# A change to a kernel

A Trainium2 kernel in Tile. Each change is traced through the code before it is run; then its result is given, and at the end why.

## The inputs

From the reference program:

~~~python
D_MODEL = 1024
BATCH = 1
SEQ = 512
DEPTH = 2
N_HEADS_A = 4
HEAD_DIM_A = 128
WIDTH_A = N_HEADS_A * HEAD_DIM_A
CONV_A = 4
CHUNK = 64
SSM_WIDTH = 512
SSM_GROUP = 16
N_GROUPS = SSM_WIDTH // SSM_GROUP
SSM_STATE = 64
D_IN_AB = 4 * WIDTH_A + 2 * N_HEADS_A + SSM_WIDTH
D_MIX_AB = WIDTH_A + SSM_WIDTH
POOL_WINDOWS = (2, 4, 8, 16)
POOL_GROUP = D_MODEL // len(POOL_WINDOWS)
MEM_LEN = 256
N_HEADS_X = 4
HEAD_DIM_X = D_MODEL // N_HEADS_X
D_FF = 2816
CONV_FFN = 3
RMS_EPS = 1e-6
N_EVEN = (DEPTH + 1) // 2
N_ODD = DEPTH // 2
kernel_name = "hybrid_deltanet_s5_pool_decoder"
~~~

The reference program's inputs, by name, type and shape:

~~~text
x: float32 [1, 512, 1024]
mem: float32 [1, 256, 1024]
norm_mix_g: float32 [2, 1024]
norm_xa_g: float32 [2, 1024]
norm_ffn_g: float32 [2, 1024]
norm_mem_g: float32 [1024]
norm_final_g: float32 [1024]
w_in_ab: float32 [1, 1024, 2568]
conv_qkv_a: float32 [1, 4, 1536]
a_log_a: float32 [1, 4]
dt_bias_a: float32 [1, 4]
onorm_g_a: float32 [1, 128]
ssm_lambda_re: float32 [1, 32, 64]
ssm_lambda_im: float32 [1, 32, 64]
ssm_b_re: float32 [1, 32, 64, 16]
ssm_b_im: float32 [1, 32, 64, 16]
ssm_c_re: float32 [1, 32, 16, 64]
ssm_c_im: float32 [1, 32, 16, 64]
ssm_d: float32 [1, 32, 16]
ssm_log_dt: float32 [1, 32]
w_glu_b: float32 [1, 512, 512]
b_glu_b: float32 [1, 512]
w_out_ab: float32 [1, 1024, 1024]
pool_w: float32 [1, 4, 256, 256]
pool_scale: float32 [1, 1024]
xa_wq: float32 [2, 1024, 1024]
xa_wkv: float32 [2, 1024, 2048]
xa_wo: float32 [2, 1024, 1024]
ffn_w_up: float32 [2, 1024, 5632]
ffn_conv: float32 [2, 3, 5632]
ffn_w_down: float32 [2, 2816, 1024]
~~~

## The kernel

This version passes the check below. Parts that the changes do not touch are left out, as marked.

~~~python
import math
from contextlib import ExitStack
from itertools import chain
import numpy as np
import concourse.bass as bass
import concourse.bacc as bacc
import concourse.tile as tile
from concourse import mybir
from concourse.bass_utils import run_bass_kernel_spmd
from concourse.masks import make_identity
F32 = mybir.dt.float32
F32R = mybir.dt.float32r
I32 = mybir.dt.int32
AF = mybir.ActivationFunctionType
ALU = mybir.AluOpType
AX = mybir.AxisListType
T = 512
D = 1024
KT = D // 128
MEM = 256
DFF = 2816
FT = DFF // 128
GROUPS = ((0, 8), (8, 16), (16, 22))
WINDOWS = (2, 4, 8, 16)
EPS = 1e-6
SMALL = {}
_c = 0
for _n, _w in (
    ("g_mix", 16), ("g_xa", 16), ("g_ffn", 16), ("g_mem", 8), ("g_final", 8),
    ("conv", 48), ("ffn_conv", 2 * 2 * FT * 3), ("pool_scale", 8),
    ("onorm", 1), ("b_glu", 4), ("ssm_d", 16), ("a_log", 4), ("dt_bias", 4),
    ("lam_re", 16), ("lam_im", 16), ("log_dt", 16),
):
    SMALL[_n] = (_c, _w)
    _c += _w
NSMALL = _c
MIX = """
k0 k3 ba rs k1 rb bt k2 kc1 kc2 su3 su0 kc0 kc3 qp3 qc3 sk0 sk1 sk2 sk3 ssk gc eg vp1 vc1 rg su1 sw0 rk dec1 dec0 kh1
sw1 vp3 vc3 kh2 st0 sd0 dec3 dec2 kh0 su2 am2 am0 am1 kh3 sc0 vt3 am3 i i i i i i vp0 vc0 st1 sd1 vp2 vc2 sc1 i sy0 i
i i i i gp1 ga1 gp3 ga3 i sw2 i gp2 ga2 qp1 qc1 i i i i vt1 qp2 qc2 qp0 qc0 gp0 ga0 i ea0 sy1 i vt2 i qk1 qs1 qr1 i
st2 sd2 i i qk0 qs0 qr0 i ea1 i i i i i i i i i i ea2 ea3 i mem qk2 qs2 qr2 kt2 eb2 qk3 qs3 qr3 ya0 ya1 B ya3 B eb3
sc2 ya2 eb1 eb0 sw3 xa0 xa3 xa2 B xa1 yb0 yb3 yb2 yb1 B kt1 xb0 vt0 kt0 B xb2 B W2 sy2 xb1 xb3 B kt3 B B U0 U2 U1 B U3
W1 W0 B cs0 W3 co0 cw1 B co1 B B cs1 B B cw2 st3 sd3 cs2 B cw3 sc3 co3 co2 B B ld so B sy3 B B rr B B yo2 B B B B yo3
yo1 gu0 B yo0 gu1 gu2 B gu3 B B
""".split()
POOL = (5, 6, 9, 10, 12, 13, 14, 15, 20, 21, 22, 23, 24, 27, 28, 29, 36)
class Net:
    def __init__(self, tc, A, ctx):
        self.tc, self.nc, self.A = tc, tc.nc, A
        nc = self.nc
        P = lambda name, bufs, **k: ctx.enter_context(tc.tile_pool(name=name, bufs=bufs, **k))
        self.cp = P("cp", 1)
        self.wp = P("wp", 1)
        self.wx = None
        self.ap_ = P("ap", 56)
        self.sc = None
        self.tp = P("tp", 8)
        self.zp = P("zp", 4)
        self.rp = P("rp", 2)
        self.dp = P("dp", 4, space=bass.MemoryType.DRAM)
        self.n = 0
        self.units = []
        self.pool_units = ()
        self.area = None
        self.tset = "n"
        self.prepped = {}
        self.loaded = {}
        self.ui = 0
        self.small = self.cp.tile([128, NSMALL], F32, name="small")
        o, w = SMALL["g_mix"]
        nc.scalar.dma_start(self.small[:, o : o + w], A["small"][:, o : o + w])
        self.ident = self.cp.tile([128, 128], F32, name="ident")
        make_identity(nc, self.ident)
        self.ones = self.cp.tile([128, 128], F32, name="ones")
        nc.gpsimd.memset(self.ones, 1.0)
    def behind(self, ins, gate):
        self.tc.add_manual_dep(ins.ins, gate.ins.name, mybir.DependencyInfo(mybir.DependencyClass.NoSync, mybir.DependencyReason.DATA), reason="order")
    def sm(self, name, i=0, n=1):
        o, w = SMALL[name]
        return self.small[:, o + i : o + i + n]
    def nm(self, s):
        self.n += 1
        return f"{s}_{self.n}"
    def t(self, dt=F32, s="t", shape=(128, T)):
        return self.ap_.tile(list(shape), dt, tag="a", name=self.nm(s))
    def tiny(self, n, s="y", dt=F32):
        return self.tp.tile([128, n], dt, tag=f"{self.tset}{n}", name=self.nm(s))
    def dram(self, s):
        return self.dp.tile([128, 4, 128], F32, tag=s, name=self.nm(s))
    def column(self, n, s="y"):
        if self.area is None:
            return self.tiny(n, s)
        if self.cur + n > 1024:
            self.cur = 0
        self.cur += n
        return self.area[:, self.cur - n : self.cur]
    def psum(self, s="ps", shape=(128, 512)):
        return self.ps.tile(list(shape), F32, tag="ps", name=self.nm(s))
    LOOK = 2
    PAD = 8
    def _load(self, i):
        if i not in self.loaded:
            src = self.units[i]
            self.loaded[i] = self.wp.tile([128, src.shape[1]], F32, tag="raw", bufs=3, name=self.nm("raw"))
            self.nc.sync.dma_start(self.loaded[i], src)
    def _prep(self, i):
        nc = self.nc
        self._load(i)
        raw = self.loaded[i]
        n = raw.shape[1]
        p, b = (self.wx, 1) if self.wx and i % 5 == 4 else (self.wp, 4)
        H = p.tile([128, n], F32R, tag="wh", bufs=b, name=self.nm("wh"))
        L = p.tile([128, n], F32R, tag="wl", bufs=b, name=self.nm("wl"))
        nc.scalar.copy(H, raw)
        if i in self.pool_units:
            nc.scalar.activation(L, raw, AF.Copy, scale=-1.0)
            nc.gpsimd.dma_start(L, self.units[i], accum_op=ALU.add)
        else:
            nc.vector.tensor_tensor(L, raw, H.bitcast(F32), ALU.subtract)
        self.prepped[i] = (H, L)
    def first(self, N, src):
        nc = self.nc
        n = self.units[0].shape[1] // 2
        for i in range(2):
            self.loaded[i] = self.wp.tile([128, 2 * n], F32, tag="raw", bufs=3, name=self.nm("raw"))
            self.prepped[i] = tuple(self.wp.tile([128, 2 * n], F32R, tag=q, bufs=4, name=self.nm(q)) for q in ("wh", "wl"))
        x = [self.t(F32, "x") for _ in range(KT)]
        def part(i, p):
            nc.sync.dma_start(self.loaded[i][:, p], self.units[i][:, p])
            H, L = self.prepped[i]
            nc.scalar.copy(H[:, p], self.loaded[i][:, p])
            nc.vector.tensor_tensor(L[:, p], self.loaded[i][:, p], H[:, p].bitcast(F32), ALU.subtract)
        halves = slice(0, n), slice(n, 2 * n)
        for k in range(KT):
            nc.sync.dma_start(x[k], src[k])
            if k in (0, 2):
                part(0, halves[k // 2])
            self.norm_tile(N, x[k], square=False)
        for k in range(KT):
            if k < 2:
                part(1, halves[k])
# ... lines 142 to 144 left out
    def w(self):
        i = self.ui
        for j in range(i, min(i + 1 + self.LOOK, len(self.units))):
            if j not in self.prepped:
                self._prep(j)
        for j in range(i, min(i + 3, len(self.units))):
            self._load(j)
        self.ui += 1
        return self.prepped[i]
    def mm3(self, ps, w, x, start, stop):
        mm = self.nc.tensor.matmul
        (wh, wl), (xh, xl) = w, x
        mm(ps, wh, xh, start=start, stop=False)
        mm(ps, wh, xl, start=False, stop=False)
        mm(ps, wl, xh, start=False, stop=stop)
    def split_from(self, src, s="hl", shape=(128, T)):
        H = self.t(F32R, s + "h", shape)
        L = self.t(F32R, s + "l", shape)
        self.nc.scalar.copy(H, src)
        self.nc.vector.tensor_tensor(L, src, H.bitcast(F32), ALU.subtract)
        return H, L
    def rsqrt(self, v, n, s="rs", out=None):
        nc = self.nc
        y = out if out is not None else self.tiny(n, s)
# ... lines 169 to 180 left out
        return y
    def norm_begin(self, gname, gi, n=T, quick=False):
        return dict(g=gname, gi=gi, n=n, hl=[], ks=[], acc=None, cnt=0, sq=0, quick=quick)
    def norm_tile(self, N, x, split=True, hl=None, at=None, defer=None, square=True):
        nc = self.nc
        k = N["cnt"]
        at = k if at is None else at
        N["cnt"] += 1
        n = N["n"]
        if split:
            g = self.sm(N["g"], N["gi"] * KT + at)
            H, L = hl or (self.t(F32R, "xh", (128, n)), self.t(F32R, "xl", (128, n)))
# ... lines 193 to 202 left out
    def norm_square(self, N, x):
        nc = self.nc
        k = N["sq"]
        N["sq"] += 1
        sq = self.t(F32, "sq", (128, N["n"]))
        nc.scalar.activation(sq, x, AF.Square)
        if k == 0:
            N["acc"] = sq
        else:
            eng = nc.gpsimd if k < 6 and not N["quick"] else nc.vector
            eng.tensor_tensor(N["acc"], N["acc"], sq, ALU.add)
    def norm_end(self, N, eps=EPS, div=D):
        nc = self.nc
        nt = N["n"] // 128
        ps = self.psum("ss", (128, 4, 128))
        for c in range(nt):
            nc.tensor.transpose(ps[:, c, :], N["acc"][:, c * 128 : (c + 1) * 128], self.ident)
        v = self.tiny(nt, "ms")
        nc.vector.reduce_sum(v, ps[:, :nt, :], AX.X)
        nc.vector.tensor_scalar(v, v, 1.0 / div, eps, ALU.mult, ALU.add)
        N["r"] = self.cp.tile([128, nt], F32, name=self.nm("r"))
        self.rsqrt(v, nt, out=N["r"])
        return N["r"]
    def row(self, r, cols, s="rB", sb=True):
        nc = self.nc
        ps = self.psum("row")
        for j, c in enumerate(cols):
            nc.tensor.transpose(ps[:, j * 128 : (j + 1) * 128], r[:, c : c + 1].to_broadcast([128, 128]), self.ident)
        if not sb:
            return ps
        n = 128 * len(cols)
        B = self.t(F32, s, (128, n))
        nc.scalar.copy(B, ps[:, :n])
        return B
    def sel_const(self):
        self.sel = self.cp.tile([128, 32], F32R, name="sel")
        self.nc.vector.memset(self.sel.bitcast(F32), 0.0)
        for i in range(3):
            p = slice(32 * i, 32 * i + 32)
            self.nc.scalar.copy(self.sel[p, :], self.ident[p, p])
    def rows3(self, r, n):
        nc = self.nc
        v = nc.vector
        R = self.rp.tile([128, 128], F32, tag="R3", name=self.nm("R3"))
# ... lines 247 to 253 left out
        ps = self.psum("R3")
        nc.tensor.transpose(ps[:, :128], R, self.ident)
        RT = self.rp.tile([128, 128], F32R, tag="RT", name=self.nm("RT"))
        nc.scalar.copy(RT, ps[:, :128])
        return RT
    def rowr(self, RT, cols, add=None):
        ps = self.psum("row")
        mm = self.nc.tensor.matmul
        for j, c in enumerate(cols):
            o = ps[:, j * 128 : (j + 1) * 128]
            mm(o, self.sel[:, c : c + 1].to_broadcast([128, 128]), RT, start=True, stop=add is None)
            if add is not None:
                mm(o, self.identr, add, start=False, stop=True)
        return ps
    def mem_norm(self):
        nc = self.nc
        N = self.norm_begin("g_mem", 0, MEM, True)
        for q in range(2):
            H4, L4 = (self.zp.tile([128, 4, MEM], F32R, tag="z", name=self.nm("mz")) for _ in range(2))
            mem = self.wp.tile([128, 4 * MEM], F32, tag="raw", bufs=3, name=self.nm("mem"))
            nc.sync.dma_start(mem, self.A["memT"][q])
            for k in range(4):
                self.norm_tile(N, mem[:, k * MEM : (k + 1) * MEM], hl=(H4[:, k, :], L4[:, k, :]))
        return N
    def keys(self, ks, N):
        nc = self.nc
        held = []
# ... lines 281 to 306 left out
    def values(self, vs, N):
        nc = self.nc
        r = N["r"]
        for nb in range(2):
            pss = [self.psum("vp") for _ in range(2)]
            for q in range(4):
                w = self.w()
                for kk in range(2):
                    k = 2 * q + kk
                    sl = slice(kk * 512, (kk + 1) * 512)
                    for mt in range(2):
                        ms = slice(mt * 128, (mt + 1) * 128)
                        H, L = N["hl"][k]
# ... lines 320 to 322 left out
            for mt in range(2):
                H = self.t(F32R, "vh")
                L = self.t(F32R, "vl")
# ... lines 326 to 329 left out
    def attention(self, x, N, kv, after):
        nc = self.nc
        ks, vs = kv[:2]
        r16 = self.tp.tile([128, 4], F32, tag="r16", bufs=2, name=self.nm("r16"))
        os_ = []
        qs, ptok = [], {}
        def Q(u):
            qs.append(self.split_from(self.proj_ps(N), "q"))
            if u == 0:
                r = self.norm_end(N)
                nc.vector.tensor_scalar_mul(r16, r, 1.0 / 16.0)
# ... lines 341 to 365 left out
        def PT(h):
            pT = []
            for mt in range(2):
                ps = self.psum("pT")
                for c in range(4):
                    nc.tensor.transpose(ps[:, c * 128 : (c + 1) * 128], ptok[h][c // 2][:, c % 2, mt * 128 : (mt + 1) * 128], self.ident)
                pT.append(self.split_from(ps, "pt"))
            return pT
        def PV(h, pT):
            for d in range(2):
                ps = self.psum("pv")
                col = (h * 2 + d) * 128
                nb_, off = col // 512, col % 512
                for mt in range(2):
                    v = vs[nb_ * 2 + mt]
                    self.mm3(ps, (v[0][:, off : off + 128], v[1][:, off : off + 128]), pT[mt], mt == 0, mt == 1)
                os_.append(self.split_from(ps, "o"))
        pj = self.proj_residual(x, os_, after, 3, (4, 6, 8))
# ... lines 384 to 398 left out
        for _ in pj:
            pass
    def proj_residual(self, x, hl, after, lead, stages, end=KT):
        nc = self.nc
        pss = {}
        n = stages[-1]
        def part(m, a, b):
            if m not in pss:
                pss[m] = (self.w(), self.psum("op"))
            w, ps = pss[m]
            for k in range(a, b):
                sl = slice(k * 128, (k + 1) * 128)
                self.mm3(ps, (w[0][:, sl], w[1][:, sl]), hl[k], k == 0, k == n - 1)
            if b == n:
                nc.vector.tensor_tensor(x[m], ps, x[m], ALU.add)
                if after:
                    after(m)
# ... lines 416 to 422 left out
        for m in range(lead, end):
            part(m, 0, n)
            yield
    def last_residual(self, x, hl, N, out):
        nc = self.nc
        v = nc.vector
        n, h = len(hl), T // 2
        half = (slice(0, h), slice(h, T))
        xg, ws, ps, last, r, rB = {}, {}, {}, {}, {}, {}
        def whole(m):
            self.norm_tile(N, x[m], split=False)
            xg[m] = self.t(F32, "xg")
            nc.scalar.activation(xg[m], x[m], AF.Copy, scale=self.sm(N["g"], m))
# ... lines 436 to 455 left out
        def stats(e):
            pss = self.psum("ss")
            for c in range(2):
                sl = slice(c * 128, (c + 1) * 128)
                nc.tensor.matmul(pss[:, c : c + 1], acc[:, half[e]][:, sl], self.ones[:, 0:1], start=True, stop=False)
                nc.tensor.matmul(pss[:, c : c + 1], last[e][:, sl], self.ones[:, 0:1], start=False, stop=True)
            ms = self.tiny(2, "ms")
            v.tensor_scalar(ms, pss[:, :2], 1.0 / D, EPS, ALU.mult, ALU.add)
            r[e] = self.rsqrt(ms, 2)
        def row(e):
            p = self.row(r[e], range(2), sb=False)[:, :h]
            q = self.t(F32, "rB", (128, h))
            nc.scalar.copy(q, p)
            rB[e] = p, q
        def store(e):
            for ms, pool, queue in ((3,), 0, nc.sync), ((4, 5), 0, nc.sync), ((0, 1), 1, nc.scalar), ((6, 7), 0, nc.sync), ((2,), 1, nc.scalar):
                o = self.t(F32, "fo", (128, len(ms), h))
                for i, m in enumerate(ms):
                    if pool:
                        nc.gpsimd.tensor_tensor(o[:, i, :], xg[m][:, half[e]], rB[e][1], ALU.mult)
                    else:
                        v.scalar_tensor_tensor(o[:, i, :], x[m][:, half[e]], self.sm(N["g"], m), rB[e][0], ALU.mult, ALU.mult)
                q = queue if e else nc.sync
                q.dma_start(out[ms[0] : ms[-1] + 1, :, half[e]].rearrange("m p t -> p m t"), o)
# ... lines 480 to 492 left out
    def ffn(self, l, x, N, before_last, after):
        nc = self.nc
        rB = None
        hid = []
        def up(j, half):
            return self.proj_ps(N)
        def taps(j, half, ps):
            h = self.t(F32, "h")
            nc.vector.tensor_tensor(h, ps, rB, ALU.mult)
            c0 = ((l * 2 + half) * FT + j) * 3
            cw = lambda i: self.sm("ffn_conv", c0 + i)
            a = self.t(F32, "a")
            nc.scalar.activation(a, h, AF.Copy, scale=cw(2))
            nc.vector.scalar_tensor_tensor(a[:, 1:], h[:, : T - 1], cw(1), a[:, 1:], ALU.mult, ALU.add)
            nc.vector.scalar_tensor_tensor(a[:, 2:], h[:, : T - 2], cw(0), a[:, 2:], ALU.mult, ALU.add)
            if half == 0:
                nc.scalar.activation(a, a, AF.Silu)
            return a
        def join(g, v):
            nc.vector.tensor_tensor(g, g, v, ALU.mult)
            hid.append(self.split_from(g, "f"))
        for gi, (j0, j1) in enumerate(GROUPS):
            hid.clear()
            for j in range(j0, j1):
                p0 = up(j, 0)
                if rB is None:
# ... lines 519 to 521 left out
                    g = taps(j, 0, p0)
                else:
                    g = taps(j, 0, p0)
                    p1 = up(j, 1)
                v = taps(j, 1, p1)
                join(g, v)
            n = j1 - j0
            if gi == 2 and before_last:
                before_last()
            if l == 1 and gi == 2:
                self.last_residual(x, list(hid), *after)
                return
            for _ in self.proj_residual(x, list(hid), after if gi == 2 else None, 2, (n - 1, n)):
                pass
    def pool_mixer(self, x, N, bg, after):
        nc = self.nc
        ws = [self.w(), self.w()]
        for t in self.wb:
            nc.gpsimd.memset(t[:, :, : self.PAD], 0.0)
        def mm(m):
            gi, e = m // 2, m % 2
            w = ws[gi // 2]
            ps = self.psum("pl")
            for kk in range(2):
                o = (gi % 2) * 512 + kk * 256 + e * 128
                self.mm3(ps, (w[0][:, o : o + 128], w[1][:, o : o + 128]), N["hl"][gi * 2 + kk], kk == 0, kk == 1)
            return ps
        pss = {}
        order = (4, 5, 6, 7, 2, 3, 0, 1)
        for i, m in enumerate(order):
            if i == 4:
                r = self.norm_end(N)
            pss[m] = mm(m)
            if i >= 4:
                z = self.t(F32, "plz")
                nc.scalar.copy(z, pss[m])
                pss[m] = z
        rB = self.row(r, range(4))
        v = nc.vector
        defer = []
        for gi in (2, 3, 1, 0):
            win = WINDOWS[gi]
            at = lambda t, sh: t[:, :, self.PAD - sh : self.PAD - sh + T]
            z, ping, pong = self.wb
            for e in range(2):
                v.tensor_tensor(at(z, 0)[:, e, :], pss[2 * gi + e], rB, ALU.mult)
            cur, sh = z, 1
            while sh < win:
                v.tensor_tensor(at(ping, 0), at(cur, 0), at(cur, sh), ALU.add)
                cur, ping, pong = ping, pong, ping
                sh *= 2
            cur = at(cur, 0)
            v.tensor_tensor(cur[:, :, : win - 1], cur[:, :, : win - 1], self.cnt[:, gi : gi + 1, : win - 1].to_broadcast([128, 2, win - 1]), ALU.mult)
            for f in defer:
                f()
            defer = []
            v.scalar_tensor_tensor(cur, cur, 1.0 / win, at(z, 0), ALU.mult, ALU.subtract)
            for e in range(2):
                m = 2 * gi + e
                v.scalar_tensor_tensor(x[m], cur[:, e, :], self.sm("pool_scale", m), x[m], ALU.mult, ALU.add)
                after(m, defer)
            self.run(bg, 3)
        for f in defer:
            f()
    def run(self, bg, n=None):
        while n is None or n > 0:
            if next(bg, bg) is bg:
                return
            if n is not None:
                n -= 1
    def pool_consts(self):
        nc = self.nc
        self.cnt = self.cp.tile([128, 4, 16], F32, name="cnt")
        nc.gpsimd.memset(self.cnt, 1.0)
        for gi, win in enumerate(WINDOWS):
            for t in range(win - 1):
                nc.gpsimd.memset(self.cnt[:, gi, t : t + 1], float(win) / (t + 1))
    def exp_tiny(self, x, n, em1=False, gate=None):
        nc = self.nc
        v = nc.vector
        xc, r = (self.tiny(n, s) for s in ("ex", "er"))
        k, p = (self.column(n, s) for s in ("ek", "ep"))
        i = v.tensor_scalar(xc, x, -87.0, 87.0, ALU.max, ALU.min)
        if gate is not None:
            self.behind(i, gate)
        v.tensor_scalar(k, xc, 1.4426950408889634, 12582912.0, ALU.mult, ALU.add)
        v.tensor_scalar(k, k, 12582912.0, None, ALU.subtract)
        v.scalar_tensor_tensor(r, k, -0.693359375, xc, ALU.mult, ALU.add)
        v.scalar_tensor_tensor(r, k, 2.12194440e-4, r, ALU.mult, ALU.add)
# ... lines 611 to 613 left out
        v.tensor_scalar(xc.bitcast(I32), k, 127.0, 8388608.0, ALU.add, ALU.mult)
        o = self.tiny(n, "eo")
        if em1:
            v.tensor_mul(o, p, xc)
            v.scalar_tensor_tensor(o, xc, -1.0, o, ALU.add, ALU.add)
        else:
            v.scalar_tensor_tensor(o, p, 1.0, xc, ALU.add, ALU.mult)
        return o
    def log1p_tiny(self, e, n):
        v = self.nc.vector
        s, z = (self.tiny(n, q) for q in ("ls", "lz"))
        p = self.column(n, "lp")
        v.tensor_scalar(s, e, 2.0, None, ALU.add)
# ... lines 627 to 635 left out
    def dn_consts(self):
        nc = self.nc
        self.triu = self.cp.tile([128, 128], F32, name="triu")
        nc.gpsimd.memset(self.triu, 1.0)
        nc.gpsimd.affine_select(self.triu, self.triu, pattern=[[1, 128]], base=0, channel_multiplier=-1, compare_op=ALU.is_ge, fill=0.0)
        self.neg = self.cp.tile([128, 128], F32R, name="neg")
        self.identr = self.cp.tile([128, 128], F32R, name="identr")
        nc.scalar.activation(self.neg, self.triu, AF.Copy, bias=-8192.0, scale=8192.0)
        nc.scalar.copy(self.identr, self.ident)
    def proj_ps(self, N):
        w = self.w()
        ps = self.psum("in")
        for i, k in enumerate(N["ks"]):
            sl = slice(k * 128, (k + 1) * 128)
            self.mm3(ps, (w[0][:, sl], w[1][:, sl]), N["hl"][i], i == 0, i == KT - 1)
        return ps
    def scaled(self, ps, rB):
        self.nc.vector.tensor_tensor(ps, ps, rB, ALU.mult)
        return ps
    def conv_silu(self, h, ci):
        nc = self.nc
        a = self.t(F32, "cv")
        cw = lambda i: self.sm("conv", ci * 4 + i)
        nc.scalar.activation(a, h, AF.Copy, scale=cw(3))
        for sh in (1, 2, 3):
            nc.vector.scalar_tensor_tensor(a[:, sh:], h[:, : T - sh], cw(3 - sh), a[:, sh:], ALU.mult, ALU.add)
        nc.scalar.activation(a, a, AF.Silu)
        return a
    def square(self, x):
        sq = self.t(F32, "sq")
        self.nc.scalar.activation(sq, x, AF.Square)
        return sq
    def sumsq(self, squares, ps=None, o=0):
        if ps is None:
            ps = self.psum("tr")
        for h, sq in enumerate(squares):
            for c in range(4):
                self.nc.tensor.matmul(ps[:, o + h * 4 + c : o + h * 4 + c + 1], sq[:, c * 128 : (c + 1) * 128], self.ones[:, 0:1], start=True, stop=True)
        return ps[:, : 4 * len(squares)]
    def mixer0(self, N, kv_out, x):
        nc = self.nc
        v = nc.vector
        CS = [slice(c * 128, (c + 1) * 128) for c in range(4)]
        b3 = lambda t: t.rearrange("p (c s) -> p c s", c=4)
        per = lambda: [None] * 4
        mp = lambda n, s: self.mp.tile([128, n], F32, name=s)
        wba = self.mp.tile([128, KT, 8], F32, name="wba")
        nc.sync.dma_start(wba, self.A["wba"].rearrange("p (k c) -> p k c", c=8))
        wb = self.zp.tile([128, KT, 128], F32R, tag="z", name="wb")
# ... lines 685 to 687 left out
        Zin = self.zp.tile([128, 32, 32], F32, tag="z", name=self.nm("Zin"))
# ... lines 689 to 693 left out
        hl = [None] * 8
        oT = per()
        D = {}
        beta, ba = mp(16, "beta"), mp(32, "ba")
# ... lines 698 to 701 left out
        def k(h):
            kps[h] = self.proj_ps(N)
        def kc(h):
            kT[h] = self.conv_silu(self.scaled(kps[h], D["rB"]), 4 + h)
            sqk[h] = self.square(kT[h])
        def rs():
            D["r"] = self.norm_end(N)
            self.ssm_params(N["last"])
        def rb():
            D["rB"] = self.row(D["r"], range(4))
        def ba_():
            psb = self.psum("ba")
            for k in range(KT):
                for i in range(2):
                    nc.tensor.matmul(psb, wb[:, k, :], N["hl"][k][i], start=k + i == 0, stop=k == KT - 1 and i == 1)
            D["bf"] = self.t(F32, "bf")
            nc.scalar.copy(D["bf"], psb)
        def bt_():
# ... lines 720 to 742 left out
            v.scalar_tensor_tensor(g4, g4, -1.0, eo[:, 32:36].rearrange("p (h o) -> p h o", o=1).to_broadcast([128, 4, 4]), ALU.mult, ALU.mult)
        def vp(h):
            pps["v", h] = self.proj_ps(N)
        def vc(h):
            vT[h] = self.conv_silu(self.scaled(pps["v", h], D["rB"]), 8 + h)
        def gp(h):
            pps["g", h] = self.proj_ps(N)
        def ga(h):
            gs[h] = self.t(F32, "gt")
            nc.scalar.activation(gs[h], self.scaled(pps["g", h], D["rB"]), AF.Silu)
        def qp(h):
            pps["q", h] = self.proj_ps(N)
        def qc(h):
            qT[h] = self.conv_silu(self.scaled(pps["q", h], D["rB"]), h)
            sqq[h] = self.square(qT[h])
        def sk(h):
            if "ssk" not in D:
                D["ssk"] = self.psum("tr")
            self.sumsq([sqk[h]], D["ssk"], 4 * h)
        def ssk():
            va = self.tiny(16, "ssk")
            v.tensor_scalar(va, D["ssk"][:, 0:16], EPS, None, ALU.add)
            self.rsqrt(va, 16, out=rkG[:, 0:16])
        def gc():
            psg = self.psum("G")
            nc.tensor.matmul(psg[:, 0:16], self.triu, g, start=True, stop=True)
            nc.tensor.matmul(psg[:, 16:32], self.ones, g, start=True, stop=True)
            v.tensor_copy(G3[:, 0:16], psg[:, 0:16])
            v.tensor_copy(G3[:, 32:48], psg[:, 16:32])
            v.tensor_tensor(G3[:, 16:32], G3[:, 32:48], G3[:, 0:16], ALU.subtract)
            v.tensor_copy(Gb[:, 0:16], G)
            v.tensor_copy(Gb[:, 16:32], beta)
        def rg():
            D["RG"] = self.rows3(Gb, 32)
        def eg():
            v.tensor_copy(eG3, self.exp_tiny(G3, 48))
            v.tensor_copy(rkG[:, 16:32], eG)
            v.tensor_copy(sKb, eG3[:, 16:32])
            v.tensor_mul(sK, beta, eG)
        def rk():
            D["Rk"] = self.rows3(rkG, 32)
        def dec(h):
            ps = self.rowr(D["RG"], range(4 * h, 4 * h + 4), self.neg)
            d = decT[h] = self.t(F32, "dec")
            for c in range(4):
                nc.scalar.activation(d[:, CS[c]], ps[:, CS[c]], AF.Relu, bias=G[:, 4 * h + c : 4 * h + c + 1], scale=-1.0)
            nc.scalar.activation(d, d, AF.Exp, scale=-1.0)
        def khat(h):
            ps = self.rowr(D["Rk"], range(4 * h, 4 * h + 4))
            v.tensor_tensor(kT[h], kT[h], ps, ALU.mult)
            ps = self.rowr(D["RG"], range(16 + 4 * h, 20 + 4 * h))
            Kb[h] = self.t(F32, "kb")
            v.tensor_tensor(Kb[h], kT[h], ps, ALU.mult)
        def amat(h):
            ps = self.psum("At")
            for c in range(4):
                nc.tensor.matmul(ps[:, CS[c]], kT[h][:, CS[c]], Kb[h][:, CS[c]], start=True, stop=True)
            a = At[h] = self.t(F32, "At")
            v.tensor_tensor(a, ps, decT[h], ALU.mult)
            for b in range(4):
                o = Zin[32 * b : 32 * b + 32, :, 4 * h : 4 * h + 4]
                i = b3(a)[32 * b : 32 * b + 32, :, 32 * b : 32 * b + 32]
                nc.scalar.copy(o.rearrange("p t c -> p c t"), i)
        def vtr(h):
            ps = self.psum("vt")
            for c in range(4):
                nc.tensor.transpose(ps[:, CS[c]], vT[h][:, CS[c]], self.ident)
            for c in range(4):
                hc = 4 * h + c
                nc.scalar.activation(vT[h][:, CS[c]], ps[:, CS[c]], AF.Copy, scale=beta[:, hc : hc + 1])
        def ktok(h):
            ps = self.psum("kt")
            for c in range(4):
                nc.tensor.transpose(ps[:, CS[c]], kT[h][:, CS[c]], self.ident)
            x1, x2 = Kbg[h], Kbar[h] = self.t(F32, "kbg"), self.t(F32, "kbar")
            for c in range(4):
                hc = 4 * h + c
                v.tensor_scalar_mul(x1[:, CS[c]], ps[:, CS[c]], sK[:, hc : hc + 1])
                nc.scalar.activation(x2[:, CS[c]], ps[:, CS[c]], AF.Copy, scale=sKb[:, hc : hc + 1])
        def qk(h):
            ps = self.psum("qk")
            for c in range(4):
                nc.tensor.matmul(ps[:, CS[c]], kT[h][:, CS[c]], qT[h][:, CS[c]], start=True, stop=True)
            a = decT[h]
            v.tensor_tensor(a, ps, a, ALU.mult)
            QK[h] = a
        def qs(h):
            sq = ssq[:, 4 * h : 4 * h + 4]
            v.tensor_scalar(sq, self.sumsq([sqq[h]]), EPS, None, ALU.add)
        def qr(h):
            assert QK[h] is not None
            ps = self.rowr(D["Rk"], range(16 + 4 * h, 20 + 4 * h))
            v.tensor_tensor(qT[h], qT[h], ps, ALU.mult)
        def invert():
            self.area = None
            X = self.px.tile([128, 32, 32], F32, tag="px", name=self.nm("X"))
            v.memset(X, 0.0)
            v.memset(X.rearrange("p t s -> p (t s)")[:, ::33], 1.0)
            Zt = self.zp.tile([128, 32, 32], F32, tag="z", name=self.nm("Zt"))
            v.transpose(Zt.rearrange("p t s -> p (t s)"), Zin.rearrange("p t m -> p (t m)"))
            tmp = self.zp.tile([128, 1024], F32, tag="z", name=self.nm("Xt"))
# ... lines 844 to 849 left out
            XT = tmp.rearrange("p (s t) -> p s t", s=32)
# ... lines 851 to 866 left out
        def i():
            if "inv" not in D:
                assert None not in At
                D["inv"] = invert()
            next(D["inv"])
        def block(h, lev):
            E = self.t(F32, "E")
            nc.gpsimd.memset(E, 0.0)
            w = 32 << lev
            for b in range(0, 128, 2 * w):
                p, q = slice(b, b + w), slice(b + w, b + 2 * w)
                nc.scalar.copy(b3(E)[p, :, q], b3(At[h])[p, :, q])
            return E
        def e0(h):
            assert D["inv"]
            E0[h] = block(h, 0)
        def e1(h):
            assert E0[h] is not None
            D["E1", h] = block(h, 1)
        def ystage(h, E):
            assert Xl[h] is not None
            ps = self.psum("Y")
            for c in range(4):
                nc.tensor.matmul(ps[:, CS[c]], E[:, CS[c]], Xl[h][:, CS[c]], start=True, stop=True)
            Y = self.t(F32, "Y")
            nc.scalar.copy(Y, ps)
            return Y
        def xstage(h, Y, both):
            p2 = self.psum("Xu")
            for c in range(4):
                nc.tensor.matmul(p2[:, CS[c]], Y[:, CS[c]], Xu[h][:, CS[c]], start=True, stop=True)
            if both:
                p1 = self.psum("Xl")
                for c in range(4):
                    nc.tensor.matmul(p1[:, CS[c]], Xu[h][:, CS[c]], Y[:, CS[c]], start=True, stop=True)
                v.tensor_tensor(Xl[h], Xl[h], p1, ALU.subtract)
            v.tensor_tensor(Xu[h], Xu[h], p2, ALU.subtract)
        def y0(h):
            Y0[h] = ystage(h, E0[h])
        def x0(h):
            xstage(h, Y0[h], True)
            D["x0", h] = True
        def y1(h):
            assert D["x0", h]
            Y1[h] = ystage(h, D["E1", h])
        def x1(h):
            xstage(h, Y1[h], False)
            D["x1", h] = True
        def uw(lst, h, a, b, s):
            assert D["x1", h]
            ps = self.psum(s)
            for c in range(4):
                nc.tensor.matmul(ps[:, CS[c]], a[:, CS[c]], b[:, CS[c]], start=True, stop=True)
            lst[h] = self.t(F32, s)
            nc.scalar.copy(lst[h], ps)
        def cw(c):
            pw = self.psum("wS")
            S = D["S", c - 1]
            for h in range(4):
                nc.tensor.matmul(pw[:, CS[h]], WT[h][:, CS[c]], S[:, CS[h]], start=True, stop=True)
            vn = self.t(F32, "vn")
            for h in range(4):
                v.tensor_tensor(vn[:, CS[h]], U[h][:, CS[c]], pw[:, CS[h]], ALU.subtract)
            D["vn", c] = [vn[:, CS[h]] for h in range(4)]
        def vns(c):
            return D["vn", c] if c else [U[h][:, CS[0]] for h in range(4)]
        def cs(c):
            pS = self.psum("S")
            for h in range(4):
                nc.tensor.matmul(pS[:, CS[h]], Kbar[h][:, CS[c]], vns(c)[h], start=True, stop=True)
            Sn = self.t(F32, "S")
            if c == 0:
                v.tensor_copy(Sn, pS)
            else:
                for h in range(4):
                    hc = 4 * h + c
                    v.scalar_tensor_tensor(Sn[:, CS[h]], D["S", c - 1][:, CS[h]], eGL[:, hc : hc + 1], pS[:, CS[h]], ALU.mult, ALU.add)
            D["S", c] = Sn
        def co(c):
            po = self.psum("o")
            for h in range(4):
                if c:
                    nc.tensor.matmul(po[:, CS[h]], D["S", c - 1][:, CS[h]], qT[h][:, CS[c]], start=True, stop=False)
                nc.tensor.matmul(po[:, CS[h]], vns(c)[h], QK[h][:, CS[c]], start=c == 0, stop=True)
            for h in range(4):
                if c == 0:
                    oT[h] = self.t(F32, "oT")
                nc.scalar.copy(oT[h][:, CS[c]], po[:, CS[h]])
            D["o", c] = True
        def so():
            assert all(D["o", c] for c in range(4))
            sso = self.sumsq([self.square(o) for o in oT])
            c_ = self.rsqrt(ssq, 16)
            v.tensor_scalar_mul(c_, c_, 128.0 ** -0.5)
            m2 = self.tiny(16, "m2")
            v.tensor_mul(m2, c_, c_)
            v.tensor_tensor(m2, m2, sso, ALU.mult)
            v.tensor_scalar(m2, m2, 1.0 / 128, EPS, ALU.mult, ALU.add)
            self.rsqrt(m2, 16, out=ro)
            v.tensor_mul(ro, ro, c_)
            D["ro"] = ro
        def rr():
            D["Ro"] = self.rows3(D["ro"], 16)
        def yo(h):
            ps = self.rowr(D["Ro"], range(4 * h, 4 * h + 4))
            a = self.t(F32, "ya")
            v.scalar_tensor_tensor(a, oT[h], self.sm("onorm"), gs[h], ALU.mult, ALU.mult)
            v.tensor_tensor(a, a, ps, ALU.mult)
            hl[h] = self.split_from(a, "mx")
        def sw_(j):
            sw[j] = self.ssm_weights(j)
        def su(j):
            us[j] = self.ssm_u(N, j, D["rB"])
        def sc(j):
            self.ssm_scan(j, us[j], sw[j])
        def sy(j):
            ys[j] = self.ssm_out(j, us[j], sw[j])
            gl[j] = self.split_from(ys[j], "gl", (128, 128, 4))
        def gu(m):
# ... lines 986 to 993 left out
            s = self.t(F32, "sig")
            nc.scalar.activation(s, ps, AF.Sigmoid, bias=self.sm("b_glu", m))
            s4 = s.rearrange("p (n q) -> p n q", q=4)
            v.tensor_tensor(s4, s4, ys[m], ALU.mult)
            hl[4 + m] = self.split_from(s, "mx")
        def mem():
            assert None not in Xl
            mem = self.mem_norm()
            kv_out.extend([[], [], mem])
            D["bg"] = chain(self.keys(kv_out[0], mem), self.values(kv_out[1], mem))
        def ld():
            for k in range(KT):
                x.append(self.t(F32, "x"))
                nc.sync.dma_start(x[k], self.A["xT"][k])
        def z():
            ps = self.psum("warm")
            for _ in range(3):
                nc.tensor.matmul(ps, self.identr, N["hl"][0][0], start=True, stop=True)
        do = dict(z=z,
            k=k, kc=kc, rs=rs, rb=rb, ba=ba_, bt=bt_, vp=vp, gp=gp, qp=qp, ssk=ssk, gc=gc, rg=rg, eg=eg, rk=rk, dec=dec, kh=khat, am=amat,
            vt=vtr, kt=ktok, qk=qk, i=i, ea=e0, eb=e1, ya=y0, xa=x0, yb=y1, xb=x1, U=lambda h: uw(U, h, Xu[h], vT[h], "U"), W=lambda h: uw(WT, h, Kbg[h], Xu[h], "W"),
            cw=cw, cs=cs, co=co, so=so, rr=rr, yo=yo, sw=sw_, su=su, st=lambda j: self.ssm_stationary(sw[j]), sd=lambda j: self.ssm_local(sw[j]), vc=vc, ga=ga, qc=qc, qs=qs, qr=qr, sk=sk, sc=sc, sy=sy, gu=gu, mem=mem, B=lambda: next(D["bg"], 0), ld=ld,
        )
        for s in MIX:
            f = s.rstrip("0123456789")
            do[f](*([int(s[len(f) :])] if f != s else []))
        assert next(D["inv"], 0) == 0 and None not in hl and next(D["bg"], 0) == 0 and len(x) == KT
        return hl
    def ssm_params(self, gate):
        self.tset = "q"
        nc = self.nc
        v = nc.vector
        lr, li = self.sm("lam_re", 0, 16), self.sm("lam_im", 0, 16)
        y = lambda s, n=16: self.tiny(n, s)
        j4 = lambda t: t.rearrange("p (j k) -> p j k", k=4)
        one = lambda t, k: j4(t)[:, :, k : k + 1].rearrange("p j o -> p (j o)")
        kv = self.cp.tile([128, 4], F32, name="kvec")
        for k in range(4):
            nc.gpsimd.memset(kv[:, k : k + 1], float(k + 1))
        kb = kv.rearrange("p (o k) -> p o k", o=1).to_broadcast([128, 16, 4])
        jb = lambda t: t.rearrange("p (j o) -> p j o", o=1).to_broadcast([128, 16, 4])
        den, dn2 = y("den"), y("dn2")
        nc.vector.tensor_mul(den, lr, lr)
        nc.vector.tensor_mul(dn2, li, li)
        nc.vector.tensor_add(den, den, dn2)
        nc.vector.reciprocal(den, den)
        dt = self.exp_tiny(self.sm("log_dt", 0, 16), 16, gate=gate)
        x, ang, X4, k = y("sx"), y("ang"), y("X4", 64), y("angk", 64)
        v.tensor_mul(x, lr, dt)
# ... lines 1043 to 1047 left out
        v.tensor_scalar(k, A4, 0.15915494309189535, 12582912.0, ALU.mult, ALU.add)
        v.tensor_scalar(k, k, 12582912.0, None, ALU.subtract)
        for c in (6.28125, 0.001934051513671875, 1.2556659146019252e-06):
            v.scalar_tensor_tensor(A4, k, -c, A4, ALU.mult, ALU.add)
# ... lines 1052 to 1070 left out
        self.lp = lp = self.mp.tile([128, 3, 16, 5], F32, name="lp")
# ... lines 1072 to 1076 left out
        self.m4 = self.mp.tile([128, 16], F32, name="m4")
        v.tensor_scalar(self.m4, one(em1, 3), 1.0, None, ALU.add)
        rot = self.mp.tile([128, 2, 16], F32, name="rot")
# ... lines 1080 to 1102 left out
        self.bs = self.mp.tile([128, 2, 16, 4], F32, name="bs")
# ... lines 1104 to 1107 left out
        r16 = self.mp.tile([128, 2, 16], F32, name="r16s")
        q15 = lambda i: self.rQ[:, i, :, 15:16].rearrange("p j o -> p (j o)")
        g = nc.gpsimd
        ta, tb = (self.mp.tile([128, 16], F32, name=q) for q in ("r16a", "r16b"))
# ... lines 1112 to 1118 left out
        self.dd = self.mp.tile([32, 16, 32], F32, name="dd")
        sh = [32, 16, 32]
# ... lines 1121 to 1123 left out
    def rot_powers(self, r, n, s):
        g = self.nc.gpsimd
        T_ = self.mp.tile([128, 2, 16, n], F32, name=s)
        tmp = self.mp.tile([128, 2, 16, n // 2], F32, name=s + "t")
# ... lines 1128 to 1131 left out
        while m < n:
            for o, cnt, base, mul in ((m, 1, m // 2, m // 2), (m + 1, m - 1, 1, m)):
                sh = [128, 16, cnt]
                A_, B_ = (T_[:, q, :, mul : mul + 1].to_broadcast(sh) for q in range(2))
# ... lines 1136 to 1146 left out
    def ssm_weights(self, ut):
# ... lines 1148 to 1157 left out
        def combo(out, a, sa, b, sb, sub):
            t, u = (v4(self.t(F32, "sw", (128, 256)), 16) for _ in range(2))
            g.tensor_tensor(t, a, sa, ALU.mult)
            g.tensor_tensor(u, b, sb, ALU.mult)
            for (o, x), (_, y) in zip(halves(t, out), halves(u, out)):
                g.tensor_tensor(o, x, y, ALU.subtract if sub else ALU.add)
        br, bi = Sc(self.bs[:, 0, js, :]), Sc(self.bs[:, 1, js, :])
        wr, wi = self.t(F32, "wbr"), self.t(F32, "wbi")
        cre = self.pp.tile([128, 4, 5, 32], F32, tag="cre", bufs=2, name=self.nm("cre"))
        cim = self.pp.tile([128, 4, 5, 32], F32, tag="cim", bufs=2, name=self.nm("cim"))
# ... lines 1168 to 1197 left out
        wr, wi, cre, cim = (W[k] for k in ("wr", "wi", "cre", "cim"))
# ... lines 1199 to 1210 left out
        wr, wi, cre, cim = (W[k] for k in ("wr", "wi", "cre", "cim"))
        ps = self.psum("w3")
# ... lines 1213 to 1223 left out
    def ssm_u(self, N, ut, rB):
        nc = self.nc
        ps = self.proj_ps(N)
        A = self.t(F32, "sp", (128, 4, 128))
        q4 = lambda t: t.rearrange("p (n q) -> p q n", q=4)
        nc.vector.tensor_tensor(A, q4(ps), q4(rB), ALU.mult)
        d = self.dram("du")
        nc.scalar.dma_start(d, A)
        U = self.t(F32, "su", (128, 4, 128))
        for tau in range(4):
            nc.scalar.dma_start(U[tau * 32 : tau * 32 + 32], d[:, tau, :].rearrange("(j c) n -> c j n", j=4))
        return U
    def ssm_scan(self, ut, U, W):
# ... lines 1237 to 1261 left out
        L = lambda t: t[:, :, 0:127]
        R = lambda t: t[:, :, 1:128]
# ... lines 1264 to 1272 left out
    def ssm_out(self, ut, U, W):
# ... lines 1274 to 1277 left out
        py = self.psum("sy", S3)
        for j in range(4):
            nc.tensor.matmul(py[:, j, :], W["cre"][:, j, 1:5, :], xr[:, j, :], start=True, stop=False)
            nc.tensor.matmul(py[:, j, :], W["cim"][:, j, 1:5, :], xi[:, j, :], start=False, stop=False)
            nc.tensor.matmul(py[:, j, :], W["w3"][:, j, :], U[:, j, :], start=False, stop=True)
        y = self.t(F32, "sg", S3)
        nc.scalar.activation(y, py, AF.Gelu_apprx_tanh)
        d = self.dram("dy")
        nc.scalar.dma_start(d, y)
        o = self.t(F32, "so", (128, 4, 128))
        for j in range(4):
            nc.scalar.dma_start(o[j * 32 : j * 32 + 32], d[:, j, :].rearrange("(t c) n -> c t n", t=4))
        return o.rearrange("p q n -> p n q")
def trunk(tc, A, out, ctx):
# ... lines 1292 to 1294 left out
    U = n.units
    n.pool_units = POOL
    mix = dict(k=("w_in", 0), su=("w_in", 4), vp=("w_in", 8), gp=("w_in", 12), qp=("w_in", 16))
    b = 0
    for s in MIX:
        f = s.rstrip("0123456789")
        if f in mix:
            w, o = mix[f]
            U.append(A[w][o + int(s[len(f) :])])
        elif f == "gu" and s in ("gu0", "gu2"):
            U.append(A["wglu"][int(s[2:]) // 2])
        elif f == "B":
            if b % 2 == 0:
                U.append(A["wk0"][b // 2] if b < 16 else A["wv0"][b // 2 - 8])
            b += 1
    assert b == 32
    for l in range(2):
        if l == 1:
            n.pool_units += tuple(len(U) + i for i in range(2, 19, 2))
            U += [A["pool"][i] for i in (0, 1)]
            U += [A["wv1"][i] for i in range(8)] + [A["wk1"][i] for i in range(3, 8)]
        else:
            U += [A["wout"][i] for i in range(8)]
        U += [A[f"wq{l}"][i] for i in range(8)] + [A[f"wo{l}"][i] for i in range(8)]
        for gi, (j0, j1) in enumerate(GROUPS):
            U += [A[f"up{l}"][i] for i in range(2 * j0, 2 * j1)]
            if l == 0 and gi == 2:
                U += [A["wk1"][i] for i in range(3)]
            U += [A[f"dn{l}_{gi}"][i] for i in range(8)]
    n.sel_const()
    n.dn_consts()
    n.pool_consts()
    psum = dict(space=bass.MemoryType.PSUM)
    with tc.tile_pool(name="mp", bufs=1) as n.mp, tc.tile_pool(name="mix", bufs=1) as n.pp, tc.tile_pool(name="ps", bufs=6, **psum) as n.ps, tc.tile_pool(name="px", bufs=1, **psum) as n.px:
        N = n.norm_begin("g_mix", 0, quick=True)
        E = mybir.EngineType
        n.area, n.cur = n.px.tile([128, 1024], F32, tag="px", name="area"), 0
        with tc.manual_schedule(engines={E.PE, E.SP, E.Activation, E.DVE}):
            n.first(N, A["xT"])
        kv = []
        x = []
        hl = n.mixer0(N, kv, x)
        N = n.norm_begin("g_xa", 0)
        for _ in n.proj_residual(x, hl, lambda m: n.norm_tile(N, x[m]), 3, (4, 6, 7, 8)):
            pass
    with tc.tile_pool(name="win", bufs=1) as wpool, tc.tile_pool(name="wx", bufs=1) as n.wx, tc.tile_pool(name="ps8", bufs=8, **psum) as n.ps:
        n.LOOK = 3
        for l in range(2):
            if l == 1:
                N = n.norm_begin("g_xa", 1)
                bg = chain(n.values(kv[1], kv[2]), kv[3])
                n.wb = [wpool.tile([128, 2, n.PAD + T], F32, name=n.nm("wb")) for _ in range(3)]
                n.pool_mixer(x, Nn, bg, lambda m, q: n.norm_tile(N, x[m], at=m, defer=q))
                n.run(bg)
            Nf = n.norm_begin("g_ffn", l)
            n.attention(x, N, kv, lambda m: n.norm_tile(Nf, x[m]))
            Nn = n.norm_begin("g_final", 0) if l else n.norm_begin("g_mix", 1)
            def next_keys():
                kv[:2] = [], []
                kv.append(n.keys(kv[0], kv[2]))
                n.run(kv[3], 6)
            n.ffn(l, x, Nf, None if l else next_keys, (Nn, out) if l else lambda m: n.norm_tile(Nn, x[m]))
def blocks(w):
    K, M = w.shape
    a = w.reshape(K // 128, 128, M // 128, 128).transpose(2, 1, 0, 3)
    return np.ascontiguousarray(a.reshape(M // 128, 128, K))
def cols(v):
    return v.reshape(-1, 128).T
def arrange(inp):
    f = {k: np.asarray(v) for k, v in inp.items()}
    A = {}
    A["xT"] = np.ascontiguousarray(f["x"][0].T.reshape(KT, 128, T))
    A["memT"] = np.ascontiguousarray(f["mem"][0].T.reshape(2, 4, 128, MEM).transpose(0, 2, 1, 3).reshape(2, 128, 4 * MEM))
    small = np.zeros((128, NSMALL), np.float32)
    def put(name, a):
        o, w = SMALL[name]
        small[:, o : o + w] = a.reshape(128, w)
# ... lines 1372 to 1374 left out
    put("ffn_conv", f["ffn_conv"].transpose(0, 2, 1).reshape(2 * 2 * FT, 128, 3).transpose(1, 0, 2))
    put("pool_scale", cols(f["pool_scale"][0]))
    put("onorm", f["onorm_g_a"][0].reshape(128, 1))
    put("b_glu", cols(f["b_glu_b"][0]))
    put("ssm_d", np.tile(f["ssm_d"][0].reshape(16, 32).T, (4, 1)))
# ... lines 1380 to 1393 left out
    A["w_in"] = blocks(perm)
    A["wba"] = np.ascontiguousarray(wi[:, 2048:2056].reshape(KT, 128, 8).transpose(1, 0, 2).reshape(128, KT * 8))
    for l in range(2):
        A[f"wq{l}"] = blocks(f["xa_wq"][l])
# ... lines 1398 to 1403 left out
        for gi, (j0, j1) in enumerate(GROUPS):
# ... lines 1405 to 1408 left out
def kernel(**inputs):
    arrays = arrange(inputs)
    nc = bacc.Bacc("TRN2", target_bir_lowering=False, num_devices=1)
    A = {k: nc.dram_tensor(f"in_{k}", a.shape, mybir.dt.from_np(a.dtype), kind="ExternalInput").ap() for k, a in arrays.items()}
    out = nc.dram_tensor("out_0", (KT, 128, T), F32, kind="ExternalOutput").ap()
    with tile.TileContext(nc, schedule_with_timeline_sim=True) as tc, ExitStack() as ctx:
        trunk(tc, A, out, ctx)
    r = run_bass_kernel_spmd(nc, [{f"in_{k}": a for k, a in arrays.items()}], core_ids=[0])
    y = r.results[0]["out_0"].reshape(D, T)
    return np.ascontiguousarray(y.T)[None]
~~~

## The check

Each version is built for the chip and then run in the instruction-level simulator with its race detector on. The run must end, and the outputs must be finite and agree with the reference within bounds. A version can fail by a data race, a semaphore race, a deadlock, NaN or inf, wrong values, a read of memory that it has not written, or a refusal by the build. The simulator fills memory that was never written with NaN and refuses most reads of bytes that still belong to an earlier tile. Tile gives a tile its slot at its first write; tiles of one tag take their slots in the order in which the code first writes them, while other ready work may be reordered; a deadlock over slots is found when the kernel is built.

## Change 1, to the kernel above

~~~diff
--- before.py
+++ after.py
@@ -61,6 +61,7 @@
         self.n = 0
         self.units = []
         self.pool_units = ()
+        self.two = True
         self.area = None
         self.tset = "n"
         self.prepped = {}
@@ -95,7 +96,10 @@
         self.cur += n
         return self.area[:, self.cur - n : self.cur]
     def psum(self, s="ps", shape=(128, 512)):
-        return self.ps.tile(list(shape), F32, tag="ps", name=self.nm(s))
+        own = self.two
+        if own and s in ("in", "kp", "vp"):
+            return self.ps.tile(list(shape), F32, tag="pj", bufs=2, name=self.nm(s))
+        return self.ps.tile(list(shape), F32, tag="ps", bufs=4 if own else 8, name=self.nm(s))
     LOOK = 2
     PAD = 8
     def _load(self, i):
@@ -1339,6 +1343,7 @@
             pass
     with tc.tile_pool(name="win", bufs=1) as wpool, tc.tile_pool(name="wx", bufs=1) as n.wx, tc.tile_pool(name="ps8", bufs=8, **psum) as n.ps:
         n.LOOK = 3
+        n.two = False
         for l in range(2):
             if l == 1:
                 N = n.norm_begin("g_xa", 1)
~~~

### Trace

1. Hunks in order.
 - `self.two = True`: a Python flag, no device memory.
 - `psum`: with the flag set, tiles named "in", "kp" or "vp" go to tag "pj" with 2 slots. All others go to tag "ps" with 4. With the flag clear, everything is tag "ps" with 8.
 - `n.two = False`, inside the second `with`, before the layer loop.

2. Is there PSUM space? In the first phase every `psum` tile is at most 512 fp32 per partition, one 2 KiB bank. Tags pj and ps take 2 + 4 = 6 banks. `n.px` holds `[128, 1024]` fp32, 4 KiB, 2 banks. That makes 8, the 16 KiB per partition that the Trainium skill gives. In the second phase the ps and px pools are closed and `ps8` has 8 slots of one tag: 8 banks. It fits.

3. Is the flag set and cleared before its readers? `self.two` is set in the constructor, before any `psum` call. `n.two = False` comes after the first phase's pools close and before `pool_mixer` or `attention`. `proj_residual` with "op" in the first phase still uses tag ps with 4. Each tag has one slot count within a pool. This closes.

4. Who holds pj tiles at the start of the mixer? MIX begins `k0 k3 ba rs k1 rb bt k2 kc1 kc2 su3 su0 kc0 kc3`. `k(h)` is `kps[h] = self.proj_ps(N)`, and `proj_ps` does `ps = self.psum("in")`, so each is a pj tile.
 - k0: first pj slot.
 - k3: second pj slot.
 - ba, and rs through `norm_end` ("ss"): tag ps, slots of their own.
 - k1: third pj tile; it needs k0's or k3's slot.
 - k2: fourth; it needs a freed slot too.
 Before the change all came from six slots. k0, k3, ba, ss, k1 and row fill six, and bt and k2 can take the slots of ba and ss, whose reads, `nc.scalar.copy(D["bf"], psb)` and `reduce_sum`, depend on no later projection. So four projections could be held at once.

5. What frees k0 and k3? `kc(h)` runs `self.conv_silu(self.scaled(kps[h], D["rB"]), 4 + h)`. `scaled` multiplies the bank in place. `conv_silu` then reads it as `h`, in the activation `nc.scalar.activation(a, h, AF.Copy, scale=cw(3))` and three VectorE operations. The slot is free only after all of these. In the code kc0 and kc3 stand after k1, k2, kc1, kc2, su3 and su0.

6. Can reordering rescue it by running kc0 early? `D["rB"]` comes from `row`, whose bank has tag ps, so rB needs no pj slot itself, and kc0's in-place `scaled` writes no new tile. So the pj slots alone do not settle the question; the tile written by kc0 is looked at next.

7. `conv_silu` opens with `a = self.t(F32, "cv")`, and `t` allocates with `tag="a"`. The activation that reads kc0's bank is the first write of that "cv" tile. Tiles of one tag are first written in code order, so kc0's "cv" comes after kc1's and kc2's "cv", and after the tag-"a" tiles `A` and `U` of su3 and su0. Having 56 slots does not help: it is the order that binds. kc1's "cv" is first written from `kps[1]`.

8. The cycle, link by link:
 - k1's first matmul waits for a pj slot, held by k0 and k3.
 - k0's slot waits for kc0's activation; k3's for kc3's activation.
 - Both activations first-write "a" tiles that follow kc1's "cv".
 - kc1's "cv" reads k1's bank through `scaled`, so it waits for k1's matmuls.
 No link depends on a duration or an engine choice. Every bank of the cycle is in the two-slot tag, and nothing else frees one: the only readers of `kps[0]` and `kps[3]` are kc0 and kc3.

9. Does a left-out line break the cycle? `k`, `kc`, `proj_ps`, `scaled`, `conv_silu`, `t` and this part of MIX are printed whole. The missing parts of `first`, `norm_tile`, `rsqrt` and `bt_` only feed inputs such as rB; they cannot release `kps[0]`. `area` is in px and untouched.

10. Remaining places, briefly. The pairs `vp1 vc1` and `vp3 vc3` each consume their projection directly. `gp1 ga1 gp3 ga3` and `qp2 qc2 qp0 qc0` do too, so two slots serve there. `values` holds two "vp" tiles over four weight units, which fills tag pj; parts of `keys` and `values` are left out, so no claim is made. The four-slot tag ps holds "tr" from sk0 to ssk with few others live; this is not needed for the finding.

11. Weighing. Space and the flag's scope close. The certain fault is the second step of the mixer's key projections: four banks must be live before the first consumer in tag order, and two exist. The wait is circular on every schedule that keeps tag order, so the build should find a slot deadlock before any value is computed. No race or wrong value can be met earlier. The forecast is a deadlock.

Verdict before the run: it deadlocks (chance of passing: 4 in 100).

### Result

The version deadlocked.

~~~text
DeadlockException: Deadlock detected!
Tile R3_613_3278 (needed by I-3279, InstMemset from kernel.py::251) is waiting for a slot of tag 'R3' of pool 'rp' (bufs=2); all of that tag's slots are held by R3_142_949, R3_170_1049.
Tile cre_296_1707 (needed by I-1711, InstMemset from kernel.py::1173) is waiting for a slot of tag 'cre' of pool 'mix' (bufs=2); all of that tag's slots are held by cre_156_1005, cre_184_1107.
Tile cim_297_1708 (needed by I-1712, InstMemset from kernel.py::1173) is waiting for a slot of tag 'cim' of pool 'mix' (bufs=2); all of that tag's slots are held by cim_157_1006, cim_185_1108.
Tile in_84_571 (needed by I-572, InstMatmult from kernel.py::161) is waiting for a slot of tag 'pj' of pool 'ps' (bufs=2); all of that tag's slots are held by in_43_257, in_47_288.
Tile X_248_1425 (needed by I-1426, InstMemset from kernel.py::843) is waiting for a slot of tag 'px' of pool 'px' (bufs=1); all of that tag's slots are held by area_138.
Tile wh_106_712 (needed by I-714, InstTensorCopy from kernel.py::118) is waiting for a slot of tag 'wh' of pool 'wp' (bufs=4); all of that tag's slots are held by wh_41_253, wh_45_284, wh_82_567, wh_98_662.
Tile wl_107_713 (needed by I-715, InstActivation from kernel.py::120) is waiting for a slot of tag 'wl' of pool 'wp' (bufs=4); all of that tag's slots are held by wl_42_254, wl_46_285, wl_83_568, wl_99_663.
Tile raw_137_910 (needed by I-911, InstDMACopy from kernel.py::109) is waiting for a slot of tag 'raw' of pool 'wp' (bufs=3); all of that tag's slots are held by raw_105_710, raw_112_751, raw_123_809.
If the tiles on a line above must be live at the same time, raise bufs= for their tag or give some of them another tag.
  line 1419, in kernel: with tile.TileContext(nc, schedule_with_timeline_sim=True) as tc, ExitStack() as ctx:
~~~

## Trying a fix

Steps 4 to 8 found it. In the message, in_84_571 waits for tag pj (bufs=2), held by in_43_257 and in_47_288, the k0 and k3 banks. The repair must let kc0 and kc3 write their "cv" tiles before k1; reordering MIX keeps two slots.

~~~diff
--- before.py
+++ after.py
@@ -36,5 +36,5 @@
 NSMALL = _c
 MIX = """
-k0 k3 ba rs k1 rb bt k2 kc1 kc2 su3 su0 kc0 kc3 qp3 qc3 sk0 sk1 sk2 sk3 ssk gc eg vp1 vc1 rg su1 sw0 rk dec1 dec0 kh1
+k0 k3 ba rs rb kc0 kc3 k1 bt k2 kc1 kc2 su3 su0 qp3 qc3 sk0 sk1 sk2 sk3 ssk gc eg vp1 vc1 rg su1 sw0 rk dec1 dec0 kh1
 sw1 vp3 vc3 kh2 st0 sd0 dec3 dec2 kh0 su2 am2 am0 am1 kh3 sc0 vt3 am3 i i i i i i vp0 vc0 st1 sd1 vp2 vc2 sc1 i sy0 i
 i i i i gp1 ga1 gp3 ga3 i sw2 i gp2 ga2 qp1 qc1 i i i i vt1 qp2 qc2 qp0 qc0 gp0 ga0 i ea0 sy1 i vt2 i qk1 qs1 qr1 i
~~~

kc0 and kc3 now need only rB and their own banks, so both pj slots come free before k1 and k2, whose consumers follow. The unit order k0 k3 k1 k2 su3 su0 stays, so weights and POOL indices still match, and the PSUM total is unchanged. The main risk is keys, where held may keep more than two kp banks in left-out lines; four ps slots may also be short in the scan. Passing is more likely than not. Chance of passing: 69 in 100.

The patched version passed the check.

The run confirms that the patched version builds and passes with two slots for tag pj; it was not run on a chip. The patch cures the fault and keeps the split, but gives up the room to run k1 and k2 ahead of the first two consumers. "The repair must let kc0 and kc3" asks too much: rb and one of them ahead of k1 would likely do, untested. The keys risk, guessed at left-out lines, did not show.

## Why change 1 failed

The stated rule decides the case: first writes within a tag follow the order of the code. A bank whose release first writes a tile of tag "a" therefore waits for every tag-"a" tile that the code writes first earlier. Tag 'a' is absent from the message; that link comes from the rule and the code. Before the change the pool had six slots of one tag, so k1 got a slot with k0 and k3 still held.

On a chip. The build stops while the instructions are being ordered, so no program exists and nothing reaches a chip.

The trace in hindsight. The forecast was right, by the real cause. Step 8 decided it, resting on step 7's tag order.

Step 11 is false where it says "four banks must be live before the first consumer in tag order". That consumer is kc1's "cv", which reads k1, so three banks are needed: k0, k3 and k1. The verdict stands, since two exist.

The failed build bears out step 9: no left-out line released `kps[0]` or `kps[3]` in time. Step 10 left `keys` and `values` open; the patched version ran them with two pj slots and passed. Step 2's space sum, 2 + 4 + 2 = 8 banks, recounts correctly.

To carry over. When a shared pool tag is split into smaller ones, count the tiles of the new tag that are live before the first consumer. Then check whether the release of the held ones first writes a tile of another tag that must follow work still waiting for a slot.
